# A change to a kernel

A Trainium2 kernel in raw Bass for eight cores. Each change is traced through the code before it is run; then its result is given, and at the end why.

## The inputs

From the reference program:

~~~python
D_MODEL = 1024
BATCH = 1
SEQ = 4096
DEPTH = 1
GRID_W = 64
CTX_LEN = 256
D_MIX = D_MODEL
D_A = D_MIX // 2
D_B = D_MIX - D_A
CHUNK = 128
SGU_GROUPS = 4
SGU_CH = D_A // SGU_GROUPS
NA_HEAD_DIM = 64
NA_HEADS = D_B // NA_HEAD_DIM
WIN_R = 8
WIN_C = 16
D_IN = 3 * D_A + 4 * D_B
BRANCH_WIDTHS = (D_A, D_A, D_A, D_B, D_B, D_B, D_B)
SPLIT_POINTS = tuple(int(s) for s in np.cumsum(BRANCH_WIDTHS)[:-1])
KV_START = 3 * D_A + D_B
KV_END = 3 * D_A + 3 * D_B
EPS = 1e-6
NEG_INF = -1e30
kernel_name = "hybrid_sgu_natten_prefix_block"
_drawn_inputs = setup_inputs
def setup_inputs(seed: int = 0) -> dict:
    key = jax.random.key(seed)
    ks = jax.random.split(key, 16)
    f32 = jnp.float32
    nrm = lambda k, shape: jax.random.normal(k, shape, dtype=f32)
    return {
        "x": nrm(ks[0], (BATCH, SEQ, D_MODEL)),
        "c": nrm(ks[1], (BATCH, D_MODEL)),
        "ctx": nrm(ks[2], (BATCH, CTX_LEN, D_MODEL)),
        "c_ctx": nrm(ks[3], (D_MODEL,)),
        "w_ada": nrm(ks[4], (DEPTH, D_MODEL, 3 * D_MODEL)) * (0.5 * D_MODEL ** -0.5),
        "b_ada": nrm(ks[5], (DEPTH, 3 * D_MODEL)) * 0.02,
        "norm_g": 1.0 + 0.02 * nrm(ks[6], (DEPTH, D_MODEL)),
        "w_in": nrm(ks[7], (DEPTH, D_MODEL, D_IN)) * D_MODEL ** -0.5,
        "sgu_norm_g": 1.0 + 0.02 * nrm(ks[8], (DEPTH, D_A)),
        "w_spatial": nrm(ks[9], (DEPTH, SGU_GROUPS, CHUNK, CHUNK)) * CHUNK ** -0.5,
        "b_spatial": nrm(ks[10], (DEPTH, SGU_GROUPS, CHUNK)) * 0.02,
        "q_norm_g": 1.0 + 0.02 * nrm(ks[11], (DEPTH, NA_HEAD_DIM)),
        "k_norm_g": 1.0 + 0.02 * nrm(ks[12], (DEPTH, NA_HEAD_DIM)),
        "rpb": nrm(ks[13], (DEPTH, NA_HEADS, 2 * WIN_R - 1, 2 * WIN_C - 1)) * 0.02,
        "w_out": nrm(ks[14], (DEPTH, D_MIX, D_MODEL)) * D_MIX ** -0.5,
    }
def setup_inputs(seed=0):
    import zlib
    import numpy as np
    out = dict(_drawn_inputs(seed))
    spreads = {}
    factors = {'ctx': 5.773,
     'b_ada': 6.379,
     'norm_g': 8.0,
     'sgu_norm_g': 8.0,
     'b_spatial': 8.0,
     'q_norm_g': 8.0,
     'k_norm_g': 8.0,
     'rpb': 8.0}
    for name, (base, spread) in spreads.items():
        noise = np.random.default_rng([zlib.crc32(name.encode()), seed]).standard_normal(out[name].shape)
        drawn = base * np.exp(spread * noise) if base else spread * noise
        out[name] = __import__('jax').numpy.asarray(drawn.astype(out[name].dtype))
    for name, factor in factors.items():
        out[name] = (out[name] * factor).astype(out[name].dtype)
    return out
~~~

## The kernel

This version passes the check below. Parts that the changes do not touch are left out, as marked.

~~~python
from contextlib import ExitStack
import numpy as np
import concourse.bass as bass
from concourse import mybir
F32 = mybir.dt.float32
F32R = mybir.dt.float32r
ACT = mybir.ActivationFunctionType
ALU = mybir.AluOpType
AX = mybir.AxisListType
CORES = 8
P = 128
D = 1024
KT = D // P
SEQ, CTX = 4096, 256
DA = 512
GROUPS = 4
H, DH = 8, 64
GW = 64
ROWS = SEQ // GW // CORES
OWN = ROWS * GW
OT = OWN // P
WR, WC = 8, 16
RPR, RPC = 2 * WR - 1, 2 * WC - 1
SLOTS = 2 * ROWS
LT = SLOTS * GW // P
TILES = LT + CTX // P
GR, HC = 4, 32
NG = OWN // P
KR, KC = GR + WR - 1, HC + WC // 2
LAT = KR * KC
KEYS = LAT + CTX
CR = 3
CHUNKS = [(r * KC, min(CR, KR - r) * KC) for r in range(0, KR, CR)] + [(LAT, P), (LAT + P, P)]
LC = len(CHUNKS) - 2
TR = KR + GR - 1
TPAD = HC - WC // 2
TW = RPC + 2 * TPAD + 1
ITEMS = NG * H
EPS = 1e-6
MASKED = 1e30
HIGHEST = 3.0e38
FIRST = OT
LATE = FIRST - 1
RAW = 4
EARLY_SUMS = 2
LATE_WEIGHTS = 7
BRING = 4
NKV, NIN, NW = 2 * KT, 7 * KT, 9 * KT
C_NORM, C_SHIFT, C_SCALE, C_GATE, C_COND, C_GQ, C_GK, NCOL = (*(i * KT for i in range(5)), 6 * KT, 6 * KT + 1, 6 * KT + 2)
SLOT_OF = [GR + 2 * i for i in range(OT)] + [0, 2, GR + ROWS, GR + ROWS + 2]
B_COND = (2, 6)
B_X = ((4, 1), (0, 5), (2, 3), (4, 1))
B_RSTD = 4
B_TURN = (1, 2, 3)
FIRST_K, FIRST_V = (7, 5, 0, 1), (6, 2, 3)
COL_BANKS, TOK_BANKS = (0, 1, 2, 3), (4, 5, 6, 7)
B_SCORE = (2, 0)
B_PT, B_O = 4, (6, 7)
B_OUT = ((2, 3), (0, 1), (4, 5), (6, 7))
HALF = KT // 2
STEPS = [[(k, c) for c in range(4)] for k in range(HALF)] + [[(k, c) for k in range(HALF, KT)] for c in range(4)]
QUERY_TURNS = {0: (0, 1), 1: (2,), 3: (3,)}
POOL_SPLITS = range(NKV + 2 * KT, NKV + 3 * KT)
def k_bank(t):
    return FIRST_K[t] if t < FIRST else (7 if t % 2 else 5)
def v_bank(t):
    return FIRST_V[t] if t < LATE else (6 if t % 2 else 0)
def key_turns(t, job):
    late = [(LATE, "v"), (FIRST, "k"), (FIRST, "v"), (FIRST + 1, "k"), (FIRST + 1, "v")]
    return late.index((t, job)) if (t, job) in late else t - 1 if job == "k" else None
def turn_bank(t):
    return B_TURN[(t + 1) % 3]
def build_program(nc):
    def inp(name, shape):
        return nc.dram_tensor(name, shape, F32, kind="ExternalInput").ap()
# ... lines 76 to 85 left out
    rpb_d = inp("rpb_rows", [NG // 2, H * TR * TW])
    mask_d = inp("mask", [NG, P, LAT])
    y_d = nc.dram_tensor("y", [OWN, D], F32, kind="ExternalOutput").ap()
    v_d = nc.dram_tensor("v_rows", [SLOTS, GW, DA], F32, kind="Internal").ap()
    table_d = nc.dram_tensor("bias_tables", [NG, HC, H * TR, KC], F32, kind="Internal").ap()
    es = ExitStack()
    def sb(name, shape, dt=F32, stack=es):
        return stack.enter_context(nc.sbuf_tensor(name, shape, dt))
    def overlay(name, *stages):
        made, most = [], 0
        for stage in stages:
            with ExitStack() as here:
                made.append([sb(n, s, dt, here) for n, s, dt in stage])
            most = max(most, sum(int(np.prod(s[1:])) for _, s, _ in stage))
        sb(name, [P, most])
        return made
    def sem(name):
        return es.enter_context(nc.semaphore(name))
# ... lines 104 to 112 left out
    h_sumsq, h_meansq, h_rstd = (sb(n, [P, 2, H]) for n in ("h_sumsq", "h_meansq", "h_rstd"))
    v_sumsq, v_meansq, v_rstd = (sb(n, [P, OT, GROUPS]) for n in ("v_sumsq", "v_meansq", "v_rstd"))
    least, den, rden = sb("least", [P, 2]), sb("den", [P, 2, H]), sb("rden", [P, H])
    w_a = sb("w_a", [P, KT, 2, DA], F32R)
    raw = [sb(f"w_raw{i}", [P, DA]) for i in range(RAW)]
    act_hi, act_lo = sb("act_hi", [P, KT, OWN], F32R), sb("act_lo", [P, KT, OWN], F32R)
    v_ctx = sb("v_ctx", [P, CTX // P, DA])
# ... lines 120 to 130 left out
    (cond_latent, cond_context), (qkn0, qkn1, _, squares), at_scores = overlay(
        "at_scores", [("cond_latent", [P, D], F32), ("cond_context", [P, D], F32)],
        [("qkn0", [P, DA], F32), ("qkn1", [P, DA], F32), ("context_pad", [P, D], F32), ("squares", [P, DA], F32)],
        [("scores0", [P, KEYS], F32), ("scores1", [P, KEYS], F32)]
        + [(f"v_win{i}", [P, DA], F32) for i in (2, 3, 7)])
    cond, qkn, scores = (cond_latent, cond_context), (qkn0, qkn1), at_scores[:2]
    (normed_first, _, x_third, weighted0, normed_second, weighted1, x_fourth), streaming, spreading, gating, attending = overlay(
        "at_stream",
        [("normed_first", [P, D], F32), ("start_pad", [P, D], F32)]
# ... lines 140 to 142 left out
        + [("v_sb0", [P, DA], F32), ("v_sb1", [P, DA], F32)],
        [("spread_pad", [P, OT * DA], F32), ("gate_cond", [P, D], F32), ("gate_tanh", [P, D], F32),
         ("branch_pad", [P, 2 * OWN], F32), ("w_gate0", [P, D], F32), ("w_gate1", [P, D], F32)],
        [("v_gate", [P, OT, DA], F32), ("mixed", [P, GROUPS, OWN], F32), ("branch0", [P, OWN], F32),
         ("branch1", [P, OWN], F32)],
        [("bias0", [P, KEYS], F32), ("bias1", [P, KEYS], F32), ("v_win0", [P, DA], F32),
         ("bias_pad", [P, OT * DA - 2 * KEYS - DA], F32),
         ("p_T0", [P, len(CHUNKS), P], F32), ("p_T1", [P, len(CHUNKS), P], F32)]
        + [(f"v_win{i}", [P, DA], F32) for i in (4, 5, 6)]
        + [("bias2", [P, KEYS], F32), ("bias3", [P, KEYS], F32), ("v_win1", [P, DA], F32)])
    x_cols, hf0, hf1, s_hi0, s_hi1, s_lo0, s_lo1, v_sb0, v_sb1 = streaming
    weighted_context = (weighted0, weighted1)
    hf, s_hi, s_lo, v_sb = (hf0, hf1), (s_hi0, s_hi1), (s_lo0, s_lo1), (v_sb0, v_sb1)
    gate_cond, gate_tanh, w_gate = spreading[1], spreading[2], spreading[4:6]
    v_gate, mixed, branch = gating[0], gating[1], gating[2:4]
    bias0, bias1, v_win0, _, p_T0, p_T1, *v_win456, bias2, bias3, v_win1 = attending
    bias, p_T = (bias0, bias1, bias2, bias3), (p_T0, p_T1)
    v_win = ((v_win0, v_win1, *at_scores[2:4]), (*v_win456, at_scores[4]))
    (junk,), (ws_T, bs_bc, sgu_bc), (mask0, mask1, o_div) = overlay(
        "at_spatial", [("junk", [P, D], F32)],
        [("ws_T", [P, GROUPS, P], F32), ("bs_bc", [P, GROUPS, P], F32), ("sgu_bc", [P, DA], F32)],
        [("mask0", [P, LAT], F32), ("mask1", [P, LAT], F32), ("o_div", [P, DA], F32)])
    mask = (mask0, mask1)
    branch += [v_win[1][LC - 1], o_div]
    banks = es.enter_context(nc.psum_tensor("banks", [P, 8, DA], F32))
    bank_pairs = banks[:].rearrange("p b c -> p (b c)")
    cols_in, spatial_in = sem("cols_in"), sem("spatial_in")
# ... lines 170 to 174 left out
    v_out = [sem(f"v_out{i}") for i in range(2)]
    table_out = sem("table_out")
    vwin_in = [[sem(f"v_win_in{i}_{j}") for j in range(LC)] for i in range(2)]
    bias_in = [sem(f"bias_in{i}") for i in range(BRING)]
# ... lines 179 to 195 left out
    turned, turned_hi, turned_split = sem("qk_turned"), sem("qk_turned_hi"), sem("qk_turned_split")
    v_copied, q_copied = sem("v_copied"), sem("q_copied")
# ... lines 198 to 200 left out
    mix_done, mix_biased = sem("mix_done"), sem("mix_biased")
    ua_done, ua_gelued = sem("ua_done"), sem("ua_gelued")
    branch_used = sem("branch_used")
    ga_done, ga_tanhed, ga_silued, outa_made, outa_rounded = (
        sem("ga_done"), sem("ga_tanhed"), sem("ga_silued"), sem("outa_made"), sem("outa_rounded"))
    gate_tanhed, gate_cond_ready, gate_used, gate_summed, gate_spread, gate_made = (
        sem(n) for n in ("gate_tanhed", "gate_cond_ready", "gate_used", "gate_summed",
                         "gate_spread", "gate_made"))
    bias_cleared, bias_ready = sem("bias_cleared"), sem("bias_ready")
# ... lines 210 to 216 left out
    def w_slot(n):
        if n < NKV:
            return (w_b if n % 2 else w_a)[:, n // 2]
        return w_a[:, n % KT]
    def x_place(t):
        return {2: x_third, 3: x_fourth}.get(t, x_t[t % 2])
    def x_arrived(t):
        return (x_in[t], 16) if t < FIRST else (x_in[t % 2], 16 * (t // 2))
    def x_norm_count(t):
        return (x1_normed, 1) if t == 1 else (x_normed, max(t, 1))
    def taken(t, half):
        if t < 2:
            return x_taken_act, 2 * t + half + 1
        return (x_taken_dve, t - 1) if half else (x_taken_act, t + 3)
    def x_square_count(t):
        return t + 1 - (t >= 1) - (t >= 3)
    def normed_place(t):
        return (normed_first, normed_second, x_third, x_fourth)[t]
    def split_count(n):
        if n in POOL_SPLITS:
            return w_split_pool, n - POOL_SPLITS.start + 1
        return w_split, n + 1 - (len(POOL_SPLITS) if n >= POOL_SPLITS.stop else 0)
    def h_seq(t, half):
        return KT + 2 * (t - FIRST) + half
    def h_parts(t, half):
        ks = slice(4 * half, 4 * half + 4)
        return s_hi[t % 2][:, ks], s_lo[t % 2][:, ks]
    def three_products(bank, left, right, first, last):
        nc.tensor.matmul(bank, left[0], right[0], start=first, stop=False)
        nc.tensor.matmul(bank, left[0], right[1], start=False, stop=False)
        return nc.tensor.matmul(bank, left[1], right[0], start=False, stop=last)
    def sides(parity):
        return (slice(0, DH), slice(DH, P))[::1 - 2 * parity]
    def key_places(t, parity):
        rows, others = sides(parity)
        at = SLOT_OF[t] * GW if t < LT else SLOTS * GW + (t - LT) * P
        hi, lo = (k_T[side, parity:H:2, at:at + P] for side in (rows, others))
        return banks[rows, turn_bank(t)].rearrange("p (h c) -> p h c", h=H // 2), rows, hi, lo
    def query_piece(t, parity, row):
        rows, _ = sides(parity)
        groups, at = slice(t // 2 * 2, t // 2 * 2 + 2), (2 * (t % 2) + row) * HC
        src = banks[rows, TOK_BANKS[t]].rearrange("p (h r b c) -> p h r b c", h=H // 2, r=2, b=2)[:, :, row]
        return src, rows, *(q[rows, part, parity:H:2, groups, at:at + HC] for part in range(2))
    def group_tokens(ap, g):
        rg, half = divmod(g, 2)
        rows = ap[:, :, rg * GR * GW:(rg + 1) * GR * GW].rearrange("p a (r c) -> p a r c", c=GW)
        return rows[:, :, :, half * HC:(half + 1) * HC]
    with es, nc.Block() as block:
        @block.sync
        def _(sp):
            def load_x(t):
                if t >= FIRST + 2:
                    sp.wait_ge(x_squared, x_square_count(t - 2))
                elif t >= FIRST:
                    sp.wait_ge(*x_norm_count(t - FIRST))
                sp.dma_start(x_place(t)[:], x_d[t]).then_inc(x_arrived(t)[0], 16)
# ... lines 273 to 278 left out
            def load_mod(j):
                if j >= 3:
                    sp.wait_ge(mods_ready, 2 * (j - 2))
                    sp.wait_ge(context_weighted, 2 * (j - 2))
                sp.dma_start(w_mod[j % 3][:].rearrange("p s d -> p (s d)"), wmod_d[j]).then_inc(wmod_in[j % 3], 16)
            def load_w(n):
                if n >= RAW:
                    sp.wait_ge(*split_count(n - RAW))
                sp.dma_start(raw[n % RAW][:], w_d[n]).then_inc(raw_in[n % RAW], 16)
            def store_v(t):
                sp.wait_ge(v_copied, t + 1)
                rows = v_d[SLOT_OF[t]:SLOT_OF[t] + 2].rearrange("r c d -> (r c) d")
                sp.dma_start(rows, v_sb[t % 2][:]).then_inc(v_out[t % 2], 16)
            sp.dma_start(cols[:], cols_d).then_inc(cols_in, 16)
            for t in range(FIRST):
                load_x(t)
# ... lines 295 to 324 left out
            sp.dma_start(bs_bc[:].rearrange("p g c -> p (g c)"), bs_d.to_broadcast([P, GROUPS * P])
                         ).then_inc(spatial_in, 16)
            sp.dma_start(sgu_bc[:], sgu_d.to_broadcast([P, DA])).then_inc(spatial_in, 16)
            for n in range(NKV, NKV + KT):
                load_w(n)
            sp.wait_ge(v_done, TILES)
            sp.dma_start(gate_cond[:], cond_d.to_broadcast([P, D])).then_inc(gate_cond_in, 16)
            for b in range(2):
                sp.wait_ge(v_out[b], 16 * LT // 2)
            def load_gate(k):
                if k >= 2:
                    sp.wait_ge(gate_used, k - 1)
                sp.dma_start(w_gate[k % 2][:], wgate_d[k]).then_inc(wgate_in[k % 2], 16)
            load_gate(0)
            load_gate(1)
            gate_after = {NKV + KT + RAW: 2, NKV + KT + RAW + 1: 3, POOL_SPLITS[0]: 4, POOL_SPLITS[1]: 5,
                          POOL_SPLITS.stop + RAW: 6, POOL_SPLITS.stop + RAW + 1: 7}
            for n in range(NKV + KT, NIN):
                load_w(n)
                if n in gate_after:
                    load_gate(gate_after[n])
            def load_values(g, j):
                if g >= 2:
                    sp.wait_ge(summed_v, H * (g - 1))
                rg, half = divmod(g, 2)
                rows = slice(GR * rg + CR * j, GR * rg + min(CR * (j + 1), KR))
                first = half * TPAD
                sp.dma_start(v_win[g % 2][j][0:CHUNKS[j][1], :], v_d[rows, first:first + KC, :]
                             ).then_inc(vwin_in[g % 2][j], 16)
            def load_bias(t):
                if t >= BRING:
                    sp.wait_ge(added, t - BRING + 1)
                g, h = divmod(t, H)
                for qr in range(GR):
                    rows = table_d[g, :, h * TR + GR - 1 - qr:h * TR + GR - 1 - qr + KR, :]
                    sp.dma_start(bias[t % BRING][qr * HC:(qr + 1) * HC, 0:LAT], rows.rearrange("q r c -> q (r c)")
                                 ).then_inc(bias_in[t % BRING], 16)
            def load_mask(g):
                if g >= 2:
                    sp.wait_ge(bias_ready, H * (g - 1))
                sp.dma_start(mask[g % 2][:], mask_d[g]).then_inc(mask_in[g % 2], 16)
            sp.wait_ge(turned_split, TILES + OT)
            for parity in range(2):
                rows, others = sides(parity)
                src, dst = (q[side].rearrange("p part (h two) g n -> p (part h) two (g n)", two=2)[:, :, parity]
                            for side in (rows, others))
                sp.dma_start(dst.bitcast(F32), src.bitcast(F32)).then_inc(q_copied, 16)
            sp.wait_ge(table_out, 16 * NG)
            sp.wait_ge(mix_done, OT)
            sp.wait_ge(mix_biased, OT)
            sp.wait_ge(gate_spread, 1)
            load_mask(0)
            for t in range(BRING):
                load_bias(t)
                load_values(0, t)
                load_w(NIN + t)
            load_mask(1)
            for n in range(NIN + BRING, NIN + KT):
                load_w(n)
            for t in range(BRING, ITEMS):
                g, h = divmod(t, H)
                load_bias(t)
                if t == H + 1:
                    sp.wait_ge(outa_made, GROUPS)
                    sp.wait_ge(branch_used, 2 * GROUPS)
                    for j in range(LC):
                        load_values(1, j)
                if h >= LC and 1 <= g < NG - 1:
                    load_values(g + 1, h - LC)
                if h == 2 and 1 < g + 1 < NG:
                    load_mask(g + 1)
            sp.wait_ge(scored, ITEMS)
            for i in range(OT):
                sp.dma_start(x_res[i][:], x_d[i]).then_inc(xres_in, 16)
            for n in range(NIN + KT, NW):
                load_w(n)
            for r in range(2 * OT):
                i, half = divmod(r, 2)
# ... lines 403 to 408 left out
        def _(pool):
            nc.gpsimd.memset(ident[:], 0.0).then_inc(ident_cleared, 1)
            nc.gpsimd.memset(minus_half[:], -0.5).then_inc(half_ready, 1)
            pool.wait_ge(ident_cleared, 1)
            nc.gpsimd.affine_select(out=ident[:], in_=ident[:], compare_op=ALU.not_equal, fill=1.0, base=0,
                                    pattern=[[-1, P]], channel_multiplier=1).then_inc(ident_ready, 1)
            pool.wait_ge(half_ready, 1)
            def root_x(t):
                pool.wait_ge(x_meaned, t + 1)
                nc.gpsimd.tensor_tensor(x_rstd[:, t:t + 1], x_meansq[:, t:t + 1], minus_half[:, 0:1],
                                        ALU.pow).then_inc(x_rooted, 1)
            def root_heads(i):
                pool.wait_ge(meaned, i + 1)
                if i >= 2:
                    pool.wait_ge(qk_normed, i - 1)
                nc.gpsimd.tensor_tensor(h_rstd[:, i % 2], h_meansq[:, i % 2], minus_half[:, 0:H], ALU.pow).then_inc(rooted, 1)
            def weigh_context(j):
# ... lines 426 to 445 left out
            def split_w(n):
                pool.wait_ge(w_hi, n + 1)
                w = w_slot(n)
                nc.gpsimd.tensor_tensor(w[:, 1, :], raw[n % RAW][:], w[:, 0, :].bitcast(F32), ALU.subtract
                                        ).then_inc(w_split_pool, 1)
# ... lines 451 to 454 left out
            for t in range(OT):
                pool.wait_ge(va_meaned, t + 1)
                nc.gpsimd.tensor_tensor(v_rstd[:, t], v_meansq[:, t], minus_half[:, 0:GROUPS],
                                        ALU.pow).then_inc(va_rooted, 1)
            def mask_bias(t):
                g, b = t // H, t % BRING
                pool.wait_ge(bias_in[b], 16 * GR * (t // BRING + 1))
                pool.wait_ge(mask_in[g % 2], 16 * (g // 2 + 1))
                nc.gpsimd.tensor_tensor(bias[b][:, 0:LAT], mask[g % 2][:], bias[b][:, 0:LAT],
                                        ALU.subtract).then_inc(bias_ready, 1)
            pool.wait_ge(mix_done, OT)
            pool.wait_ge(gate_spread, 1)
            for b in range(BRING):
                nc.gpsimd.memset(bias[b][:, LAT:KEYS], 0.0).then_inc(bias_cleared, 1)
            for t in range(BRING):
                mask_bias(t)
            for c in range(GROUPS):
                pool.wait_ge(ga_silued, c + 1)
                pool.wait_ge(branch_used, GROUPS)
                nc.gpsimd.tensor_tensor(branch[c][:], branch[c][:], mixed[:, c, :], ALU.mult
                                        ).then_inc(outa_made, 1)
            for t in range(BRING, ITEMS):
                mask_bias(t)
        @block.tensor
        def _(pe):
# ... lines 480 to 592 left out
            def gate_free(c):
                if c == 0:
                    pe.wait_ge(v_copied, TILES - 1)
                else:
                    pe.wait_ge(turned_split, TILES)
            def turn_queries(step):
                for t in QUERY_TURNS.get(step, ()):
                    turn_heads(TILES + t, TOK_BANKS[t])
# ... lines 601 to 623 left out
            def u_free(c):
                pe.wait_ge(gb_silued, c + 1)
                if c < 2:
                    pe.wait_ge(gate_made, 1)
            block_of_products(NKV + 3 * KT, COL_BANKS, False, u_free, ua_done, mix)
            def score(t):
# ... lines 630 to 632 left out
                    pe.wait_ge(added, t - 1)
                else:
                    pe.wait_ge(ua_gelued, GROUPS)
                    pe.wait_ge(q_copied, 32)
                at = B_SCORE[t % 2] * DA + DA
                latent = k_T[:, h, 0:SLOTS * GW].rearrange("p (r c) -> p r c", c=GW)[
                    :, GR * rg:GR * rg + KR, half * TPAD:half * TPAD + KC]
# ... lines 640 to 728 left out
        def _(act):
            def round_w(n):
                act.wait_ge(raw_in[n % RAW], 16 * (n // RAW + 1))
                if n >= NKV + KT:
                    before, k = divmod(n - NKV - KT, KT)
                    if k < KT - 1 or n >= NIN + KT:
                        act.wait_ge(w_used, (KT - 1) * before + k + 1)
                    else:
                        act.wait_ge((q_done, gb_done, va_done, ua_done, ga_done)[before], GROUPS)
                elif n >= NKV:
                    act.wait_ge(k_done, TILES)
                nc.scalar.activation(w_slot(n)[:, 0, :], raw[n % RAW][:], ACT.Copy).then_inc(w_hi, 1)
# ... lines 741 to 746 left out
            def norm_x(t):
                act.wait_ge(x_rooted, t + 1)
                nc.scalar.activation(normed_place(t)[:], x_place(t)[:], ACT.Copy, scale=x_rstd[:, t:t + 1]
                                     ).then_inc(x_normed, 1)
            def sum_context(j, s):
                act.wait_ge(context_weighted, 2 * j + s + 1)
                nc.scalar.activation(weighted_context[s][:], weighted_context[s][:], ACT.Copy, scale=0.5,
                                     accum_out=mods[:, 1, s, j:j + 1]).then_inc(context_mods, 1)
            def tanh_cond():
                act.wait_ge(cols_in, 16)
                nc.scalar.activation(cond_tanh[:], cols[:, C_COND:C_COND + 2 * KT], ACT.Tanh, scale=0.5
                                     ).then_inc(cond_tanhed, 1)
            def take_cond():
                act.wait_ge(cond_spread, 1)
                nc.scalar.activation(cond_latent[:], bank_pairs[:, B_COND[0] * DA:B_COND[0] * DA + D], ACT.Copy
                                     ).then_inc(cond_ready, 1)
# ... lines 763 to 801 left out
            def copy_v(t):
                act.wait_ge(v_done, t + 1)
                if 2 <= t < LT:
                    act.wait_ge(v_out[t % 2], 16 * (t // 2))
                nc.scalar.activation(v_sb[t % 2][:] if t < LT else v_ctx[:, t - LT, :], banks[:, v_bank(t)],
                                     ACT.Copy).then_inc(v_copied, 1)
            def round_keys(t):
                act.wait_ge(turned, t + 1)
                for parity in range(2):
                    src, rows, hi, _ = key_places(t, parity)
                    nc.scalar.activation(hi, src, ACT.Identity, scale=cols[rows, C_GK:C_GK + 1]).then_inc(turned_hi, 1)
            def round_queries(t):
                act.wait_ge(turned, TILES + t + 1)
# ... lines 815 to 926 left out
            def exp_item(t):
                act.wait_ge(added, t + 1)
                g, h = divmod(t, H)
                if g >= 2 and h == 0:
                    act.wait_ge(divided, g - 1)
                nc.scalar.activation(scores[t % 2][:], scores[t % 2][:], ACT.Exp, scale=-1.0,
                                     bias=least[:, t % 2:t % 2 + 1], accum_out=den[:, g % 2, h:h + 1]
                                     ).then_inc(exped, 1)
            def copy_probs(t):
                act.wait_ge(p_turned, t + 1)
                if t < 2:
                    act.wait_ge(outa_made, t + 2)
                else:
                    act.wait_ge(summed_v, t - 1)
                rows = CHUNKS[0][1]
                nc.scalar.activation(p_T[t % 2][0:rows, 0:LC, :],
                                     banks[0:rows, B_PT].rearrange("p (j c) -> p j c", j=LC), ACT.Copy
                                     ).then_inc(p_copied_a, 1)
            def tanh_gate(c):
                act.wait_ge(ga_done, c + 1)
                act.wait_ge(branch_used, c + 1)
                nc.scalar.activation(branch[c][:], banks[:, TOK_BANKS[c]], ACT.Tanh, scale=0.5
                                     ).then_inc(ga_tanhed, 1)
            def round_outa(c):
                act.wait_ge(outa_made, c + 1)
                act.wait_ge(ga_done, GROUPS)
                nc.scalar.activation(act_hi[:, c, :], branch[c][:], ACT.Copy).then_inc(outa_rounded, 1)
            for k in range(HALF):
                round_w(n + k)
            for c in range(GROUPS):
                tanh_gate(c)
                if c < 2:
                    exp_item(c)
            copy_probs(0)
            exp_item(2)
            round_outa(0)
            copy_probs(1)
# ... lines 964 to 989 left out
        def _(dve):
            def split_w(n):
                dve.wait_ge(w_hi, n + 1)
                w = w_slot(n)
                nc.vector.tensor_tensor(w[:, 1, :], raw[n % RAW][:], w[:, 0, :].bitcast(F32), ALU.subtract
                                        ).then_inc(w_split, 1)
# ... lines 996 to 1002 left out
            def take_x(t):
                dve.wait_ge(x_turned, 2 * t + 2)
                nc.vector.tensor_copy(xn_T[:, 4:KT, t * P:(t + 1) * P],
                                      banks[:, B_X[t][1]].rearrange("p (k c) -> p k c", k=4)).then_inc(x_taken_dve, 1)
# ... lines 1007 to 1221 left out
            def mean_values(t):
                dve.wait_ge(va_squared, t + 1)
                nc.vector.tensor_scalar(v_meansq[:, t], v_sumsq[:, t], 1.0 / P, EPS, ALU.mult, ALU.add
                                        ).then_inc(va_meaned, 1)
# ... lines 1226 to 1259 left out
            def add_bias(t):
                dve.wait_ge(scored, t + 1)
                dve.wait_ge(bias_ready, t + 1)
                if t == 0:
                    dve.wait_ge(bias_cleared, BRING)
                if t >= 2:
                    dve.wait_ge(p_turned, t - 1)
                at = B_SCORE[t % 2] * DA + DA - LAT
                nc.vector.tensor_tensor_reduce(
                    out=scores[t % 2][:], in0=bank_pairs[:, at:at + KEYS], in1=bias[t % BRING][:], scale=1.0,
                    scalar=HIGHEST, op0=ALU.add, op1=ALU.min, accum_out=least[:, t % 2:t % 2 + 1]
                ).then_inc(added, 1)
            def copy_probs(t):
                dve.wait_ge(p_turned, t + 1)
                if t < 2:
                    dve.wait_ge(outa_made, t + 2)
                else:
                    dve.wait_ge(summed_v, t - 1)
                nc.vector.tensor_copy(p_T[t % 2][:, LC:, :],
                                      banks[:, B_PT + 1, 0:CTX].rearrange("p (j c) -> p j c", j=2)
                                      ).then_inc(p_copied_d, 1)
            def silu_gate(c):
                dve.wait_ge(ga_tanhed, c + 1)
                nc.vector.scalar_tensor_tensor(out=branch[c][:], in0=branch[c][:], scalar=1.0,
                                               in1=banks[:, TOK_BANKS[c]], op0=ALU.add, op1=ALU.mult
                                               ).then_inc(ga_silued, 1)
            def split_outa(c):
                dve.wait_ge(outa_rounded, c + 1)
                nc.vector.tensor_tensor(act_lo[:, c, :], branch[c][:], act_hi[:, c, :].bitcast(F32), ALU.subtract
                                        ).then_inc(branch_used, 1)
            for k in range(HALF):
                split_w(n + k)
            for c in range(GROUPS - 1):
                silu_gate(c)
                if c < 2:
                    add_bias(c)
            for t in range(2, 3 + GROUPS):
                copy_probs(t - 2)
                add_bias(t)
                if t == 2:
                    silu_gate(GROUPS - 1)
                if t >= 3:
                    split_outa(t - 3)
            def divide(g):
                dve.wait_ge(summed_v, H * (g + 1))
                if g:
                    dve.wait_ge(divided, g)
                nc.vector.reciprocal(rden[:], den[:, g % 2, :]).then_inc(recip_ready, 1)
                dve.wait_ge(recip_ready, g + 1)
                if g:
                    dve.wait_ge(o_turned, g)
                nc.vector.scalar_tensor_tensor(
                    out=o_div[:].rearrange("p (h d) -> p h d", h=H),
                    in0=banks[:, B_O[g % 2]].rearrange("p (h d) -> p h d", h=H), scalar=0.5,
                    in1=rden[:].unsqueeze(2).to_broadcast([P, H, DH]), op0=ALU.mult, op1=ALU.mult
                ).then_inc(divided, 1)
            def gate_outputs(g):
                dve.wait_ge(o_turned, g + 1)
                out = group_tokens(sg_T[:], g)
                src = banks[:, B_O[g % 2]].rearrange("p (a r c) -> p a r c", a=GROUPS, r=GR)
                nc.vector.tensor_tensor(out, src, out, ALU.mult).then_inc(outb_made, 1)
            def split_outputs(g):
                dve.wait_ge(outb_rounded, g + 1)
                nc.vector.tensor_tensor(group_tokens(act_lo[:, 4:8], g), group_tokens(sg_T[:], g),
                                        group_tokens(act_hi[:, 4:8], g).bitcast(F32), ALU.subtract
                                        ).then_inc(outb_split, 1)
# ... lines 1326 to 1354 left out
def grid_row(core, slot):
    if core == 0 and slot == 0:
        return WR - 1
    return min(max(ROWS * core - GR + slot, 0), SEQ // GW - 1)
def window_masks(core):
    rows = SEQ // GW
    masks = np.full((NG, GR, HC, KR, KC), MASKED, np.float32)
    for g in range(NG):
        rg, half = divmod(g, 2)
        for qr in range(GR):
            r = ROWS * core + GR * rg + qr
            r0 = min(max(r - WR // 2, 0), rows - WR)
            for kr in range(KR):
                slot = GR * rg + kr
                row = ROWS * core - GR + slot
                if core == 0 and rg == 0 and kr == 0:
                    row = grid_row(core, slot)
                if not r0 <= row < r0 + WR:
                    continue
                for qc in range(HC):
                    c0 = min(max(half * HC + qc - WC // 2, 0), GW - WC)
                    first = c0 - half * TPAD
                    masks[g, qr, qc, kr, first:first + WC] = 0.0
    return masks.reshape(NG, P, LAT)
def kernel(x, c, ctx, c_ctx, w_ada, b_ada, norm_g, w_in, sgu_norm_g, w_spatial, b_spatial, q_norm_g, k_norm_g, rpb,
           w_out):
    from concourse import bacc
    from concourse.bass_utils import run_bass_kernel_spmd
    f = lambda a: np.asarray(a, np.float32)
    x2, ctx2 = f(x)[0].reshape(SEQ // GW, GW, D), f(ctx)[0].reshape(CTX // P, P, D)
    column = lambda v: f(v).reshape(-1, P).T
    cond = f(c).reshape(1, D)
    b = f(b_ada)[0]
    both = lambda v: np.tile(f(v)[0], 2)[:, None]
    cols = np.concatenate([column(f(norm_g)[0]), column(b[:D]), column(b[D:2 * D]), column(b[2 * D:]),
                           column(cond), column(c_ctx),
                           both(q_norm_g), both(k_norm_g)], axis=1)
    channels = f(w_ada)[0].T.reshape(3, KT, P, D)
    w_mod, w_gate = channels[0:2].transpose(1, 2, 0, 3).reshape(KT, P, 2 * D), channels[2]
    blocks = f(w_in)[0].reshape(KT, P, 7, DA).transpose(2, 0, 1, 3)
    u_a, v_a, g_a, q_b, k_b, v_b, g_b = blocks
    out = f(w_out)[0].reshape(2, KT // 2, P, 2, DA).transpose(0, 3, 1, 2, 4).reshape(2 * KT, P, DA)
    weights = np.concatenate([np.stack([k_b, v_b], axis=1).reshape(2 * KT, P, DA), q_b, g_b, v_a, u_a, g_a, out])
    shared = {
        "cols": cols, "cond": cond, "w_mod": w_mod, "w_gate": w_gate, "weights": weights,
        "w_spatial_t": f(w_spatial)[0].transpose(2, 0, 1).reshape(P, GROUPS * P),
        "b_spatial": f(b_spatial)[0].reshape(1, GROUPS * P), "sgu_norm_g": f(sgu_norm_g),
    }
    padded = np.zeros((H, RPR, TW), np.float32)
    padded[:, :, TPAD:TPAD + RPC] = f(rpb)[0]
    in_maps = []
    for core in range(CORES):
        slots = [SLOT_OF[t] + r for t in range(LT) for r in range(2)]
        tiles = x2[[grid_row(core, s) for s in slots]].reshape(LT, P, D)
        rows = np.concatenate([tiles, ctx2])
        table_rows = [list(range(TR)) for _ in range(NG // 2)]
        if core == 0:
            table_rows[0][:GR] = range(RPR - GR, RPR)
        in_maps.append({
            **shared, "x_rows": rows, "x_columns": rows[FIRST:].reshape(-1, P, KT, P).transpose(0, 3, 2, 1), "mask": window_masks(core),
            "rpb_rows": np.stack([padded[:, picked] for picked in table_rows]).reshape(NG // 2, H * TR * TW)})
    in_maps = [{name: np.ascontiguousarray(a) for name, a in m.items()} for m in in_maps]
    nc = bacc.Bacc("TRN2", target_bir_lowering=False, num_devices=CORES)
    build_program(nc)
    res = run_bass_kernel_spmd(nc, in_maps, core_ids=list(range(CORES)))
    return np.concatenate([res.results[core]["y"] for core in range(CORES)]).reshape(1, SEQ, D)
~~~

## The check

Each version is built for the chip and then run in the instruction-level simulator with its race detector on. The run must end, and the outputs must be finite and agree with the reference within bounds. A version can fail by a data race, a semaphore race, a deadlock, NaN or inf, wrong values, a read of memory that it has not written, or a refusal by the build. The simulator fills memory that was never written with NaN and refuses most reads of bytes that still belong to an earlier tile.

## Change 1, to the kernel above

~~~diff
--- before.py
+++ after.py
@@ -45,6 +45,7 @@
 EARLY_SUMS = 2
 LATE_WEIGHTS = 7
 BRING = 4
+V_STORES = 4
 NKV, NIN, NW = 2 * KT, 7 * KT, 9 * KT
 C_NORM, C_SHIFT, C_SCALE, C_GATE, C_COND, C_GQ, C_GK, NCOL = (*(i * KT for i in range(5)), 6 * KT, 6 * KT + 1, 6 * KT + 2)
 SLOT_OF = [GR + 2 * i for i in range(OT)] + [0, 2, GR + ROWS, GR + ROWS + 2]
@@ -86,7 +87,7 @@
     rpb_d = inp("rpb_rows", [NG // 2, H * TR * TW])
     mask_d = inp("mask", [NG, P, LAT])
     y_d = nc.dram_tensor("y", [OWN, D], F32, kind="ExternalOutput").ap()
-    v_d = nc.dram_tensor("v_rows", [SLOTS, GW, DA], F32, kind="Internal").ap()
+    v_d = nc.dram_tensor("v_rows", [2, SLOTS, KC, DA], F32, kind="Internal").ap()
     table_d = nc.dram_tensor("bias_tables", [NG, HC, H * TR, KC], F32, kind="Internal").ap()
     es = ExitStack()
     def sb(name, shape, dt=F32, stack=es):
@@ -113,6 +114,7 @@
     h_sumsq, h_meansq, h_rstd = (sb(n, [P, 2, H]) for n in ("h_sumsq", "h_meansq", "h_rstd"))
     v_sumsq, v_meansq, v_rstd = (sb(n, [P, OT, GROUPS]) for n in ("v_sumsq", "v_meansq", "v_rstd"))
     least, den, rden = sb("least", [P, 2]), sb("den", [P, 2, H]), sb("rden", [P, H])
+    bias, mask = [sb(f"bias{i}", [P, KEYS]) for i in range(BRING)], [sb(f"mask{i}", [P, LAT]) for i in range(2)]
     w_a = sb("w_a", [P, KT, 2, DA], F32R)
     raw = [sb(f"w_raw{i}", [P, DA]) for i in range(RAW)]
     act_hi, act_lo = sb("act_hi", [P, KT, OWN], F32R), sb("act_lo", [P, KT, OWN], F32R)
@@ -131,9 +133,8 @@
     (cond_latent, cond_context), (qkn0, qkn1, _, squares), at_scores = overlay(
         "at_scores", [("cond_latent", [P, D], F32), ("cond_context", [P, D], F32)],
         [("qkn0", [P, DA], F32), ("qkn1", [P, DA], F32), ("context_pad", [P, D], F32), ("squares", [P, DA], F32)],
-        [("scores0", [P, KEYS], F32), ("scores1", [P, KEYS], F32)]
-        + [(f"v_win{i}", [P, DA], F32) for i in (2, 3, 7)])
-    cond, qkn, scores = (cond_latent, cond_context), (qkn0, qkn1), at_scores[:2]
+        [("scores0", [P, KEYS], F32), ("scores1", [P, KEYS], F32)])
+    cond, qkn, scores = (cond_latent, cond_context), (qkn0, qkn1), at_scores
     (normed_first, _, x_third, weighted0, normed_second, weighted1, x_fourth), streaming, spreading, gating, attending = overlay(
         "at_stream",
         [("normed_first", [P, D], F32), ("start_pad", [P, D], F32)]
@@ -143,27 +144,21 @@
         + [("v_sb0", [P, DA], F32), ("v_sb1", [P, DA], F32)],
         [("spread_pad", [P, OT * DA], F32), ("gate_cond", [P, D], F32), ("gate_tanh", [P, D], F32),
          ("branch_pad", [P, 2 * OWN], F32), ("w_gate0", [P, D], F32), ("w_gate1", [P, D], F32)],
-        [("v_gate", [P, OT, DA], F32), ("mixed", [P, GROUPS, OWN], F32), ("branch0", [P, OWN], F32),
-         ("branch1", [P, OWN], F32)],
-        [("bias0", [P, KEYS], F32), ("bias1", [P, KEYS], F32), ("v_win0", [P, DA], F32),
-         ("bias_pad", [P, OT * DA - 2 * KEYS - DA], F32),
-         ("p_T0", [P, len(CHUNKS), P], F32), ("p_T1", [P, len(CHUNKS), P], F32)]
-        + [(f"v_win{i}", [P, DA], F32) for i in (4, 5, 6)]
-        + [("bias2", [P, KEYS], F32), ("bias3", [P, KEYS], F32), ("v_win1", [P, DA], F32)])
+        [("v_gate", [P, OT, DA], F32), ("mixed", [P, GROUPS, OWN], F32)]
+        + [(f"branch{c}", [P, OWN], F32) for c in range(GROUPS)],
+        [(f"v_win{i}", [P, DA], F32) for i in range(LC)]
+        + [("p_T0", [P, len(CHUNKS), P], F32), ("p_T1", [P, len(CHUNKS), P], F32)]
+        + [(f"v_win{LC + i}", [P, DA], F32) for i in range(LC)])
     x_cols, hf0, hf1, s_hi0, s_hi1, s_lo0, s_lo1, v_sb0, v_sb1 = streaming
     weighted_context = (weighted0, weighted1)
     hf, s_hi, s_lo, v_sb = (hf0, hf1), (s_hi0, s_hi1), (s_lo0, s_lo1), (v_sb0, v_sb1)
     gate_cond, gate_tanh, w_gate = spreading[1], spreading[2], spreading[4:6]
-    v_gate, mixed, branch = gating[0], gating[1], gating[2:4]
-    bias0, bias1, v_win0, _, p_T0, p_T1, *v_win456, bias2, bias3, v_win1 = attending
-    bias, p_T = (bias0, bias1, bias2, bias3), (p_T0, p_T1)
-    v_win = ((v_win0, v_win1, *at_scores[2:4]), (*v_win456, at_scores[4]))
-    (junk,), (ws_T, bs_bc, sgu_bc), (mask0, mask1, o_div) = overlay(
+    v_gate, mixed, branch = gating[0], gating[1], gating[2:]
+    p_T, v_win = attending[LC:LC + 2], (attending[:LC], attending[LC + 2:])
+    (junk,), (ws_T, bs_bc, sgu_bc), (o_div,) = overlay(
         "at_spatial", [("junk", [P, D], F32)],
         [("ws_T", [P, GROUPS, P], F32), ("bs_bc", [P, GROUPS, P], F32), ("sgu_bc", [P, DA], F32)],
-        [("mask0", [P, LAT], F32), ("mask1", [P, LAT], F32), ("o_div", [P, DA], F32)])
-    mask = (mask0, mask1)
-    branch += [v_win[1][LC - 1], o_div]
+        [("o_div", [P, DA], F32)])
     banks = es.enter_context(nc.psum_tensor("banks", [P, 8, DA], F32))
     bank_pairs = banks[:].rearrange("p b c -> p (b c)")
     cols_in, spatial_in = sem("cols_in"), sem("spatial_in")
@@ -254,9 +249,9 @@
         return banks[rows, turn_bank(t)].rearrange("p (h c) -> p h c", h=H // 2), rows, hi, lo
     def query_piece(t, parity, row):
         rows, _ = sides(parity)
-        groups, at = slice(t // 2 * 2, t // 2 * 2 + 2), (2 * (t % 2) + row) * HC
+        groups, at = slice(t // 2 * 2, t // 2 * 2 + 2), slice(2 * (t % 2) + row, P, GR)
         src = banks[rows, TOK_BANKS[t]].rearrange("p (h r b c) -> p h r b c", h=H // 2, r=2, b=2)[:, :, row]
-        return src, rows, *(q[rows, part, parity:H:2, groups, at:at + HC] for part in range(2))
+        return src, rows, *(q[rows, part, parity:H:2, groups, at] for part in range(2))
     def group_tokens(ap, g):
         rg, half = divmod(g, 2)
         rows = ap[:, :, rg * GR * GW:(rg + 1) * GR * GW].rearrange("p a (r c) -> p a r c", c=GW)
@@ -287,8 +282,10 @@
                 sp.dma_start(raw[n % RAW][:], w_d[n]).then_inc(raw_in[n % RAW], 16)
             def store_v(t):
                 sp.wait_ge(v_copied, t + 1)
-                rows = v_d[SLOT_OF[t]:SLOT_OF[t] + 2].rearrange("r c d -> (r c) d")
-                sp.dma_start(rows, v_sb[t % 2][:]).then_inc(v_out[t % 2], 16)
+                for half in range(2):
+                    for r in range(2):
+                        at = r * GW + half * TPAD
+                        sp.dma_start(v_d[half, SLOT_OF[t] + r], v_sb[t % 2][at:at + KC, :]).then_inc(v_out[t % 2], 16)
             sp.dma_start(cols[:], cols_d).then_inc(cols_in, 16)
             for t in range(FIRST):
                 load_x(t)
@@ -330,73 +327,82 @@
             sp.wait_ge(v_done, TILES)
             sp.dma_start(gate_cond[:], cond_d.to_broadcast([P, D])).then_inc(gate_cond_in, 16)
             for b in range(2):
-                sp.wait_ge(v_out[b], 16 * LT // 2)
+                sp.wait_ge(v_out[b], V_STORES * 16 * LT // 2)
             def load_gate(k):
                 if k >= 2:
                     sp.wait_ge(gate_used, k - 1)
                 sp.dma_start(w_gate[k % 2][:], wgate_d[k]).then_inc(wgate_in[k % 2], 16)
-            load_gate(0)
-            load_gate(1)
-            gate_after = {NKV + KT + RAW: 2, NKV + KT + RAW + 1: 3, POOL_SPLITS[0]: 4, POOL_SPLITS[1]: 5,
-                          POOL_SPLITS.stop + RAW: 6, POOL_SPLITS.stop + RAW + 1: 7}
-            for n in range(NKV + KT, NIN):
-                load_w(n)
-                if n in gate_after:
-                    load_gate(gate_after[n])
+            def copy_queries(parity, part):
+                sp.wait_ge(turned_split, TILES + OT)
+                rows, others = sides(parity)
+                src, dst = (q[side, part].rearrange("p (h two) g n -> p h two (g n)", two=2)[:, :, parity]
+                            for side in (rows, others))
+                sp.dma_start(dst.bitcast(F32), src.bitcast(F32)).then_inc(q_copied, 16)
             def load_values(g, j):
-                if g >= 2:
+                if g == 0 and j == 0:
+                    sp.wait_ge(mix_done, OT)
+                elif g == 1 and j == 0:
+                    sp.wait_ge(outa_made, GROUPS)
+                    sp.wait_ge(branch_used, 2 * GROUPS)
+                elif g >= 2:
                     sp.wait_ge(summed_v, H * (g - 1))
                 rg, half = divmod(g, 2)
                 rows = slice(GR * rg + CR * j, GR * rg + min(CR * (j + 1), KR))
-                first = half * TPAD
-                sp.dma_start(v_win[g % 2][j][0:CHUNKS[j][1], :], v_d[rows, first:first + KC, :]
+                sp.dma_start(v_win[g % 2][j][0:CHUNKS[j][1], :], v_d[half, rows].rearrange("r c d -> (r c) d")
                              ).then_inc(vwin_in[g % 2][j], 16)
             def load_bias(t):
                 if t >= BRING:
                     sp.wait_ge(added, t - BRING + 1)
                 g, h = divmod(t, H)
-                for qr in range(GR):
-                    rows = table_d[g, :, h * TR + GR - 1 - qr:h * TR + GR - 1 - qr + KR, :]
-                    sp.dma_start(bias[t % BRING][qr * HC:(qr + 1) * HC, 0:LAT], rows.rearrange("q r c -> q (r c)")
-                                 ).then_inc(bias_in[t % BRING], 16)
+                rows = bass.AP(table_d.tensor, (g * HC * H * TR + h * TR + GR - 1) * KC,
+                               [[H * TR * KC, HC], [-KC, GR], [1, LAT]])
+                sp.dma_start(bias[t % BRING][:, 0:LAT].rearrange("(q r) c -> q r c", r=GR), rows
+                             ).then_inc(bias_in[t % BRING], 16)
             def load_mask(g):
                 if g >= 2:
                     sp.wait_ge(bias_ready, H * (g - 1))
                 sp.dma_start(mask[g % 2][:], mask_d[g]).then_inc(mask_in[g % 2], 16)
-            sp.wait_ge(turned_split, TILES + OT)
-            for parity in range(2):
-                rows, others = sides(parity)
-                src, dst = (q[side].rearrange("p part (h two) g n -> p (part h) two (g n)", two=2)[:, :, parity]
-                            for side in (rows, others))
-                sp.dma_start(dst.bitcast(F32), src.bitcast(F32)).then_inc(q_copied, 16)
-            sp.wait_ge(table_out, 16 * NG)
-            sp.wait_ge(mix_done, OT)
-            sp.wait_ge(mix_biased, OT)
-            sp.wait_ge(gate_spread, 1)
-            load_mask(0)
-            for t in range(BRING):
-                load_bias(t)
-                load_values(0, t)
-                load_w(NIN + t)
-            load_mask(1)
-            for n in range(NIN + BRING, NIN + KT):
+            load_gate(0)
+            load_gate(1)
+            gate_after = {NKV + KT + RAW: 2, NKV + KT + RAW + 1: 3, POOL_SPLITS[0]: 4, POOL_SPLITS[1]: 5,
+                          POOL_SPLITS.stop + RAW: 6, POOL_SPLITS.stop + RAW + 1: 7}
+            first_u, first_ga = NKV + 3 * KT, NKV + 4 * KT
+            for n in range(NKV + KT, NIN):
+                load_w(n)
+                if n in gate_after:
+                    load_gate(gate_after[n])
+                if first_u - RAW <= n < first_u:
+                    copy_queries(*divmod(n - first_u + RAW, 2))
+                if n == first_u:
+                    sp.wait_ge(table_out, 16 * NG)
+                    load_mask(0)
+                    load_bias(0)
+                if first_u + 1 <= n < first_u + BRING:
+                    load_bias(n - first_u)
+                if n == first_u + BRING + 2:
+                    load_mask(1)
+                if n >= NIN - LC:
+                    load_values(0, n - NIN + LC)
+            for n in range(NIN, NIN + BRING):
                 load_w(n)
             for t in range(BRING, ITEMS):
                 g, h = divmod(t, H)
                 load_bias(t)
-                if t == H + 1:
-                    sp.wait_ge(outa_made, GROUPS)
-                    sp.wait_ge(branch_used, 2 * GROUPS)
+                if t >= BRING + 2 and t < BRING + 2 + HALF:
+                    load_w(NIN + HALF + t - BRING - 2)
+                if t == H - 1:
                     for j in range(LC):
                         load_values(1, j)
                 if h >= LC and 1 <= g < NG - 1:
                     load_values(g + 1, h - LC)
                 if h == 2 and 1 < g + 1 < NG:
                     load_mask(g + 1)
+                if 2 * H <= t < 2 * H + RAW:
+                    load_w(NIN + KT + t - 2 * H)
             sp.wait_ge(scored, ITEMS)
             for i in range(OT):
                 sp.dma_start(x_res[i][:], x_d[i]).then_inc(xres_in, 16)
-            for n in range(NIN + KT, NW):
+            for n in range(NIN + KT + RAW, NW):
                 load_w(n)
             for r in range(2 * OT):
                 i, half = divmod(r, 2)
@@ -413,6 +419,8 @@
             nc.gpsimd.affine_select(out=ident[:], in_=ident[:], compare_op=ALU.not_equal, fill=1.0, base=0,
                                     pattern=[[-1, P]], channel_multiplier=1).then_inc(ident_ready, 1)
             pool.wait_ge(half_ready, 1)
+            for b in range(BRING):
+                nc.gpsimd.memset(bias[b][:, LAT:KEYS], 0.0).then_inc(bias_cleared, 1)
             def root_x(t):
                 pool.wait_ge(x_meaned, t + 1)
                 nc.gpsimd.tensor_tensor(x_rstd[:, t:t + 1], x_meansq[:, t:t + 1], minus_half[:, 0:1],
@@ -462,10 +470,6 @@
                 pool.wait_ge(mask_in[g % 2], 16 * (g // 2 + 1))
                 nc.gpsimd.tensor_tensor(bias[b][:, 0:LAT], mask[g % 2][:], bias[b][:, 0:LAT],
                                         ALU.subtract).then_inc(bias_ready, 1)
-            pool.wait_ge(mix_done, OT)
-            pool.wait_ge(gate_spread, 1)
-            for b in range(BRING):
-                nc.gpsimd.memset(bias[b][:, LAT:KEYS], 0.0).then_inc(bias_cleared, 1)
             for t in range(BRING):
                 mask_bias(t)
             for c in range(GROUPS):
@@ -633,7 +637,7 @@
                     pe.wait_ge(added, t - 1)
                 else:
                     pe.wait_ge(ua_gelued, GROUPS)
-                    pe.wait_ge(q_copied, 32)
+                    pe.wait_ge(q_copied, 64)
                 at = B_SCORE[t % 2] * DA + DA
                 latent = k_T[:, h, 0:SLOTS * GW].rearrange("p (r c) -> p r c", c=GW)[
                     :, GR * rg:GR * rg + KR, half * TPAD:half * TPAD + KC]
@@ -802,7 +806,7 @@
             def copy_v(t):
                 act.wait_ge(v_done, t + 1)
                 if 2 <= t < LT:
-                    act.wait_ge(v_out[t % 2], 16 * (t // 2))
+                    act.wait_ge(v_out[t % 2], V_STORES * 16 * (t // 2))
                 nc.scalar.activation(v_sb[t % 2][:] if t < LT else v_ctx[:, t - LT, :], banks[:, v_bank(t)],
                                      ACT.Copy).then_inc(v_copied, 1)
             def round_keys(t):
@@ -954,9 +958,9 @@
             for k in range(HALF):
                 round_w(n + k)
             for c in range(GROUPS):
-                tanh_gate(c)
                 if c < 2:
                     exp_item(c)
+                tanh_gate(c)
             copy_probs(0)
             exp_item(2)
             round_outa(0)
@@ -1289,15 +1293,13 @@
                                         ).then_inc(branch_used, 1)
             for k in range(HALF):
                 split_w(n + k)
-            for c in range(GROUPS - 1):
-                silu_gate(c)
+            for c in range(GROUPS):
                 if c < 2:
                     add_bias(c)
+                silu_gate(c)
             for t in range(2, 3 + GROUPS):
                 copy_probs(t - 2)
                 add_bias(t)
-                if t == 2:
-                    silu_gate(GROUPS - 1)
                 if t >= 3:
                     split_outa(t - 3)
             def divide(g):
@@ -1316,7 +1318,7 @@
             def gate_outputs(g):
                 dve.wait_ge(o_turned, g + 1)
                 out = group_tokens(sg_T[:], g)
-                src = banks[:, B_O[g % 2]].rearrange("p (a r c) -> p a r c", a=GROUPS, r=GR)
+                src = banks[:, B_O[g % 2]].rearrange("p (a c r) -> p a r c", a=GROUPS, r=GR)
                 nc.vector.tensor_tensor(out, src, out, ALU.mult).then_inc(outb_made, 1)
             def split_outputs(g):
                 dve.wait_ge(outb_rounded, g + 1)
@@ -1358,7 +1360,7 @@
     return min(max(ROWS * core - GR + slot, 0), SEQ // GW - 1)
 def window_masks(core):
     rows = SEQ // GW
-    masks = np.full((NG, GR, HC, KR, KC), MASKED, np.float32)
+    masks = np.full((NG, HC, GR, KR, KC), MASKED, np.float32)
     for g in range(NG):
         rg, half = divmod(g, 2)
         for qr in range(GR):
@@ -1374,7 +1376,7 @@
                 for qc in range(HC):
                     c0 = min(max(half * HC + qc - WC // 2, 0), GW - WC)
                     first = c0 - half * TPAD
-                    masks[g, qr, qc, kr, first:first + WC] = 0.0
+                    masks[g, qc, qr, kr, first:first + WC] = 0.0
     return masks.reshape(NG, P, LAT)
 def kernel(x, c, ctx, c_ctx, w_ada, b_ada, norm_g, w_in, sgu_norm_g, w_spatial, b_spatial, q_norm_g, k_norm_g, rpb,
            w_out):
@@ -1414,7 +1416,7 @@
             **shared, "x_rows": rows, "x_columns": rows[FIRST:].reshape(-1, P, KT, P).transpose(0, 3, 2, 1), "mask": window_masks(core),
             "rpb_rows": np.stack([padded[:, picked] for picked in table_rows]).reshape(NG // 2, H * TR * TW)})
     in_maps = [{name: np.ascontiguousarray(a) for name, a in m.items()} for m in in_maps]
-    nc = bacc.Bacc("TRN2", target_bir_lowering=False, num_devices=CORES)
+    nc = bacc.Bacc("TRN2", target_bir_lowering=False, num_devices=CORES, dynamic_dma_scratch_size=1024)
     build_program(nc)
     res = run_bass_kernel_spmd(nc, in_maps, core_ids=list(range(CORES)))
     return np.concatenate([res.results[core]["y"] for core in range(CORES)]).reshape(1, SEQ, D)
~~~

### Trace

1. Hunks in order.
 - `V_STORES = 4`, and `v_d` becomes `[2, SLOTS, KC, DA]`.
 - `bias` (4) and `mask` (2) become separate SBUF tensors.
 - `at_scores` loses `v_win` 2, 3 and 7. The gating stage holds four `branch` tiles. The attending stage is repacked. `at_spatial` keeps only `o_div`.
 - `query_piece` writes with step `GR`.
 - `store_v` makes four DMAs; the `v_out` waits are scaled.
 - The query copy becomes four DMAs at weights 36 to 39; `q_copied` is awaited at 64.
 - `load_values` reads `v_d[half, rows]` and carries the moved waits.
 - `load_bias` becomes one DMA with a hand-built source.
 - Loads of mask, bias, values and output weights move.
 - The pad memsets of `bias` move to the start of Pool, losing the `mix_done` and `gate_spread` waits.
 - ACT puts `exp_item` before `tanh_gate`; DVE puts `add_bias` before `silu_gate`.
 - `gate_outputs` and the host mask take the new token order.
 - `dynamic_dma_scratch_size=1024`.

2. Constants: KR = 11, KC = 40, LAT = 440, KEYS = 696, LC = 4, TR = 14, TPAD = 24, LT = 8, TILES = 10, NIN = 56, `first_u` = 40.

3. Space. New tensors add 4·696·4 + 2·440·4 = 14656 bytes per partition. `at_scores` falls from 2928 to 2048 words, so 3520 bytes return. `at_spatial` stays at 1536 words. The gating stage is 6144 words and attending 5632, under the spreading stage's 7168. Net growth is 11136 bytes, against a scratch argument of 1024; the Trainium skill gives the usual carveout as 16 KiB per partition. If the argument is bytes per partition, it frees 15360. The absolute total cannot be formed.

4. Overlay ownership. `branch2` and `branch3` lie at words 5120 to 6144, over `w_gate0`. Could a gate read still be pending when the first gelu result lands there? `u_free` for c < 2 waits `gate_made`, and TensorE completes matmuls in order, so `ua_done` follows `gate_made`. The gate bodies are left out; on the printed lines this holds. `v_win[0]` covers `v_gate`, and `load_values(0, 0)` waits `mix_done` at OT. `p_T0` covers `mixed` 0 and part of 1, `p_T1` the rest of 1 and part of 2; `outa_made` at 2 and 3 protects them. `v_win[1]` covers `mixed` 3 and `branch` 0 to 2; `outa_made` 4 and `branch_used` 8 precede its load.

5. Values in DRAM. For half 1, row 1, `at` = 64 + 24 = 88 and rows 88 to 127 are stored: 40 rows, matching `[KC, DA]`. Each tile adds 4·16 = 64 to `v_out[t % 2]`. `copy_v(2)` waits 64, `copy_v(7)` waits 192, and the SP wait is 4·16·8//2 = 256 after four tiles per slot. These counts match. `v_d[half, rows]` flattens to 120 rows for j = 0 and 80 for j = 3, equal to `CHUNKS[j][1]`.

6. Query order. `slice(2*(t%2)+row, P, GR)` gives 32 places, qc·4 + qr. For t = 3, row 1 these are 3, 7, ..., 127 in groups 2 and 3. `gate_outputs` reads `(a c r)` and the mask is `[NG, HC, GR, ...]`, so both use the same order. The four copies add 64 to `q_copied`, which is what `score` awaits. Can their new wait on `turned_split` at n = 36 block? Weight 36 has already been requested. The query turns belong to an earlier step schedule, but `round_queries`, `split_queries` and their positions are left out, so nothing is claimed from them.

7. Bias source. The base is (g·32·112 + h·14 + 3)·40, with steps 112·40 for q, −40 for r and 1 for 440 elements. For r = 0 it reads table rows 3 to 13; for r = 3, rows 0 to 10. It stays inside the 14 rows of head h. The destination is `bias[...].rearrange("(q r) c -> q r c", r=GR)`, whose second dim steps one whole partition. The Trainium skill's DMA rules warn that an SBUF-side pattern with a non-leading partition step builds and runs but mis-addresses on the chip. q and r can be merged into one 128-row dim; whether the builder does so, and whether the simulator models the fault, is not shown.

8. Bias semaphore. How much does one item now add? The old loop ran `for qr in range(GR)` and each DMA ended in `.then_inc(bias_in[t % BRING], 16)`: 64 per item. The new body issues one DMA with `.then_inc(bias_in[t % BRING], 16)`: 16 per item. The reader in `mask_bias` is `pool.wait_ge(bias_in[b], 16 * GR * (t // BRING + 1))`. The Pool hunk's context begins at the next line, the `mask_in` wait, and no other hunk reaches it. The wait therefore keeps its factor `GR`.

9. By hand. t = 0: Pool waits `bias_in[0]` ≥ 64. SP issues `load_bias(0)` at n = 40, so `bias_in[0]` reaches 16. `load_bias(1)` to `load_bias(3)` go to `bias_in[1]` to `bias_in[3]`. The next increment of `bias_in[0]` is from `load_bias(4)`, which first waits `added` ≥ 1. `add_bias(0)` waits `bias_ready` ≥ 1, and `bias_ready` comes from `mask_bias(0)`, which is the stopped Pool instruction. The cycle is Pool `mask_bias(0)`, SP `load_bias(4)`, DVE `add_bias(0)`. Even four ring turns of credit could not arrive, because the second turn needs the first item.

10. Could another increment supply the missing 48? `bias_in[i]` is a private semaphore per ring slot, and every printed increment is in `load_bias`. A DMA's increment is 16 whatever number of engines it uses, as the Trainium skill states. The 16 here cannot become 64.

11. Remaining places. Pad memsets now touch private `bias` tensors, and `bias_cleared` still reaches 4 before `add_bias(0)` proceeds. ACT's `exp_item(0)` ahead of `tanh_gate(0)` waits `added` ≥ 1, so ACT stops too, and no `ga` gating follows. At t = 7, SP's wait on `branch_used` 8 needs `split_outa(3)`, which follows `add_bias(6)`, whose bias is already requested; alone this is no cycle. `load_w(60)` at t = 6 waits for the split of 56, also no cycle alone. `load_values(0, 0)` waits for `mix_done` after `load_w(52)`; the placement of `mix` is left out.

12. Weighing. The partition-stepping destination in step 7 is possible trouble, but its effect in the check is unknown. The count in steps 8 and 9 is certain on every schedule: 16 arrives where 64 is awaited, and the only further supply lies behind that wait. The forecast is that Pool stops at the first masked bias, and SP, DVE and ACT stop behind it, so the run never ends.

Verdict before the run: it deadlocks (chance of passing: 3 in 100).

### Result

The version was refused by the build.

~~~text
AssertionError: Cannot rearrange SBTensorHandle or PSumTensorHandle across different partitions
  line 1420, in kernel: build_program(nc)
  line 260, in build_program: @block.sync
  line 379, in _: load_bias(0)
  line 359, in load_bias: sp.dma_start(bias[t % BRING][:, 0:LAT].rearrange("(q r) c -> q r c", r=GR), rows
~~~

## Trying a fix

The message names line 359, reached through `load_bias(0)` at line 379: `bias[t % BRING][:, 0:LAT].rearrange("(q r) c -> q r c", r=GR)` splits the 128 partitions of an SBUF tensor into 32 by 4. Step 7 noticed this partition-stepping dim but not that the build refuses it. The repair can name the destination as 128 rows of 440. The source already yields 32·4 rows in order qc·4 + qr, and `load_values` in the passing kernel pairs a 2-D destination with a 3-D source. One DMA therefore suffices. Behind the refusal lies the fault of step 8: one DMA adds 16, while `mask_bias` awaits `16 * GR`, or 64. Its factor `GR` can go, and the single DMA can stay.

~~~diff
--- before.py
+++ after.py
@@ -357,5 +357,5 @@
                 rows = bass.AP(table_d.tensor, (g * HC * H * TR + h * TR + GR - 1) * KC,
                                [[H * TR * KC, HC], [-KC, GR], [1, LAT]])
-                sp.dma_start(bias[t % BRING][:, 0:LAT].rearrange("(q r) c -> q r c", r=GR), rows
+                sp.dma_start(bias[t % BRING][:, 0:LAT], rows
                              ).then_inc(bias_in[t % BRING], 16)
             def load_mask(g):
@@ -467,5 +467,5 @@
             def mask_bias(t):
                 g, b = t // H, t % BRING
-                pool.wait_ge(bias_in[b], 16 * GR * (t // BRING + 1))
+                pool.wait_ge(bias_in[b], 16 * (t // BRING + 1))
                 pool.wait_ge(mask_in[g % 2], 16 * (g // 2 + 1))
                 nc.gpsimd.tensor_tensor(bias[b][:, 0:LAT], mask[g % 2][:], bias[b][:, 0:LAT],
~~~

The destination keeps its partitions in dim 0, and both sides hold 128·440 elements in the same order. Each ring turn adds 16 and is awaited as 16; the next load of a slot follows `added`. The allocations come before line 359 and raised nothing. Left are the negative source step of −40, which the build or the detector may treat badly, and the moved weight loads, whose rounding order is partly left out. Passing is more likely than not. Chance of passing: 72 in 100.

The patched version passed the check.

The run confirms that the build takes the plain `[P, LAT]` destination, and that the `bias_in` counts end the run with right values in the check; the patched version was not run on a chip. The patch cures the fault. It gives up no overlap and no part of the change, since each bias item stays one DMA. The `bias_in` hunk was not tested alone, so its need rests on the count. No other printed place needs mending.

## Why change 1 failed

The rule comes from the message: a `rearrange` of an `SBTensorHandle` or `PSumTensorHandle` may not reach across partitions, and this one splits the partition dim. It applies while the Python traces SP's block, before any semaphore is counted. Before the change each of the four DMAs took a slice of whole partitions, `qr * HC:(qr + 1) * HC`, so dim 0 stayed whole. The deadlock of steps 8 to 10 was reached by no run.

On a chip. The build refuses this version, so no program exists and nothing reaches a chip.

The trace in hindsight. Step 7 went wrong in its weighing. It saw that the second dim steps one partition, took from the skill's DMA rules that such a pattern "builds and runs", and left the builder's behaviour open. A refusal by the build was the earliest possible end and should have been weighed as one. Step 12 ranked a run-time stop first, although a refusal during tracing precedes every wait.

The count in steps 8 to 10 is right: 16 against 64, with `load_bias(4)` behind `added`. It is a second fault by the code, and the patched version does not have it.

Step 4 says that `p_T1` covers "part of 2". `p_T1` is words 2816 to 3584 and `mixed` 2 is 3072 to 3584, so it covers all of `mixed` 2; the wait for `outa_made` at 3 still protects it. Step 3 is also false: the second stage of `at_scores` is 512 + 512 + 1024 + 512 = 2560 words, so the overlay falls from 2928 to 2560 and returns 1472 bytes, not 3520. The net growth is 13184 bytes, not 11136. Neither slip bears on the refusal.

To carry over. When a DMA's SBUF side, an `SBTensorHandle` as here, is rewritten with a `rearrange` that splits the partition dim, treat it as a refusal by this builder, ahead of any semaphore count. When several DMAs are merged into one, recount the reader's wait too.
